# A change to a kernel

A Trainium2 kernel in raw Bass. Each change is traced through the code before it is run; then its result is given, and at the end why.

## The inputs

From the reference program:

~~~python
D_MODEL = 1024
BATCH = 1
SEQ = 256
DEPTH = 2
N_MIXERS = 2
DIFF_HEAD_DIM = 64
DIFF_HEADS = D_MODEL // (2 * DIFF_HEAD_DIM)
MOBA_HEAD_DIM = 64
MOBA_HEADS = D_MODEL // MOBA_HEAD_DIM
MOBA_BLOCK = 256
MOBA_TOPK = 3
Q_BLOCK = 128
MOBA_Q_CHUNK = 16
D_FF = 2816
N_EXPERTS = 8
TOP_K_EXPERTS = 2
D_EXPERT = 3584
NORM_EPS = 1e-6
SUBLN_EPS = 1e-5
N_DIFF_LAYERS = (DEPTH + 1) // 2
N_MOBA_LAYERS = DEPTH // 2
kernel_name = 'hybrid_diffattn_moba_moe_trunk'
_drawn_inputs = setup_inputs
def setup_inputs(seed: int = 0) -> dict:
    key = jax.random.key(seed)
    ks = jax.random.split(key, 18)
    D = D_MODEL
    nrm = jax.random.normal
    return {
        'x': nrm(ks[0], (BATCH, SEQ, D), jnp.float32),
        'norm_mix': 1.0 + 0.02 * nrm(ks[1], (DEPTH, D), jnp.float32),
        'norm_ffn': 1.0 + 0.02 * nrm(ks[2], (DEPTH, D), jnp.float32),
        'diff_w_qkv': nrm(ks[3], (N_DIFF_LAYERS, D, 3 * D), jnp.float32) * D ** -0.5,
        'diff_w_o': nrm(ks[4], (N_DIFF_LAYERS, D, D), jnp.float32) * D ** -0.5,
        'diff_lambda': 0.1 * nrm(ks[5], (N_DIFF_LAYERS, 4, DIFF_HEAD_DIM), jnp.float32),
        'diff_subln': 1.0 + 0.02 * nrm(ks[6], (N_DIFF_LAYERS, 2 * DIFF_HEAD_DIM), jnp.float32),
        'moba_w_qkv': nrm(ks[7], (N_MOBA_LAYERS, D, 3 * D), jnp.float32) * D ** -0.5,
        'moba_w_o': nrm(ks[8], (N_MOBA_LAYERS, D, D), jnp.float32) * D ** -0.5,
        'ffn_w_gate': nrm(ks[9], (N_DIFF_LAYERS, D, D_FF), jnp.float32) * D ** -0.5,
        'ffn_w_up': nrm(ks[10], (N_DIFF_LAYERS, D, D_FF), jnp.float32) * D ** -0.5,
        'ffn_w_down': nrm(ks[11], (N_DIFF_LAYERS, D_FF, D), jnp.float32) * D_FF ** -0.5,
        'moe_router': nrm(ks[12], (N_MOBA_LAYERS, D, N_EXPERTS), jnp.float32) * D ** -0.5,
        'moe_w_gate': nrm(ks[13], (N_MOBA_LAYERS, N_EXPERTS, D, D_EXPERT), jnp.float32) * D ** -0.5,
        'moe_w_up': nrm(ks[14], (N_MOBA_LAYERS, N_EXPERTS, D, D_EXPERT), jnp.float32) * D ** -0.5,
        'moe_w_down': nrm(ks[15], (N_MOBA_LAYERS, N_EXPERTS, D_EXPERT, D), jnp.float32) * D_EXPERT ** -0.5,
        'final_norm': 1.0 + 0.02 * nrm(ks[16], (D,), jnp.float32),
    }
def setup_inputs(seed=0):
    import zlib
    import numpy as np
    out = dict(_drawn_inputs(seed))
    spreads = {}
    factors = {}
    for name, (base, spread) in spreads.items():
        noise = np.random.default_rng([zlib.crc32(name.encode()), seed]).standard_normal(out[name].shape)
        drawn = base * np.exp(spread * noise) if base else spread * noise
        out[name] = __import__('jax').numpy.asarray(drawn.astype(out[name].dtype))
    for name, factor in factors.items():
        out[name] = (out[name] * factor).astype(out[name].dtype)
    return out
~~~

## The kernel

This version passes the check below. Parts that the changes do not touch are left out, as marked.

~~~python
import math
from contextlib import ExitStack
import numpy as np
import concourse.bass as bass
from concourse import mybir
F32 = mybir.dt.float32
F32R = mybir.dt.float32r
I32 = mybir.dt.int32
U32 = mybir.dt.uint32
ALU = mybir.AluOpType
ACT = mybir.ActivationFunctionType
AX = mybir.AxisListType
P = 128
GROUP = 512
RING = 7
# ... lines 16 to 18 left out
GS = 8
SLOT = GS * GROUP
BIG = 1e30
def trunk(nc, x, norm_mix, norm_ffn, diff_w_qkv, diff_w_o, diff_lambda, diff_subln, moba_w_qkv, moba_w_o,
          ffn_w_gate, ffn_w_up, ffn_w_down, moe_router, moe_w_gate, moe_w_up, moe_w_down, final_norm, out):
    _, T, D = x.shape
    TB = T // P
    KD = D // P
    FF = ffn_w_gate.shape[2]
    E, DE = moe_w_gate.shape[1], moe_w_gate.shape[3]
    W = 512
    NF = -(-FF // W)
    NE = DE // W
    FBW = W // P
# ... lines 33 to 45 left out
    QKV = [("qk", 0), ("v", 0), ("qk", 1), ("qk", 2), ("v", 1), ("qk", 3)]
# ... lines 47 to 49 left out
    for layer, (wqkv, wo) in enumerate(((diff_w_qkv, diff_w_o), (moba_w_qkv, moba_w_o))):
        first_slot["qkv", layer] = len(slots)
        for kind, j in QKV:
# ... lines 53 to 56 left out
        if layer == 0:
            first_slot["ffn", 0] = len(slots)
            width = [min(W, FF - c * W) for c in range(NF)]
# ... lines 60 to 69 left out
    NS = len(slots)
    paired = [s for s in range(NS) if len(slots[s][0].shape) == 4]
    full_at = [16 * sum(2 if b in paired else 1 for b in range(s % RING, s + 1, RING)) for s in range(NS)]
    first_group = [sum(g for _, g in slots[:s]) for s in range(NS + 1)]
    NG = first_group[NS]
# ... lines 75 to 93 left out
    item_slots = [("gate", 0, 1, 0), ("up", 0, 1, 0)]
# ... lines 95 to 98 left out
    item_slot = {key: j for j, key in enumerate(item_slots)}
    PAIRED = [(0, 1)] + [(c, 2) for c in range(1, NE, 2)]
    IS = len(item_slots)
    AHEAD_SLOTS = 2
    SHIFT = IS - AHEAD_SLOTS
    assert NE % 2
    IG = GS * IS
    KINDS = "sbsbsbs"
    LAST = len(KINDS)
# ... lines 108 to 126 stand in the diff
    with ExitStack() as ctx:
        def sb(name, shape, dt=F32, stack=ctx):
            return stack.enter_context(nc.sbuf_tensor(name, shape, dt))
        def sem(name):
            return ctx.enter_context(nc.semaphore(name))
        ring, wlo = [], []
        for slot in range(RING):
            raw = ExitStack()
            ring.append(sb(f"ring{slot}", [P, SLOT], F32, raw))
# ... lines 136 to 138 left out
        ahead = [sb("ahead0", [P, SLOT], F32, early)]
# ... lines 140 to 142 left out
        items = ExitStack()
# ... lines 144 to 149 left out
        items = ExitStack()
# ... lines 151 to 156 left out
        ident = sb("ident", [P, P])
        ones = sb("ones", [P, P])
        before = sb("before", [P, P])
# ... lines 160 to 192 left out
        hidT = sb("hidT", [P, FBW, T])
        early = ExitStack()
        ahead.append(sb("ahead1", [P, SLOT], F32, early))
        gain = ahead[1][:, 0:D]
        early.close()
        hhi = sb("hhi", [P, FBW, T], F32R)
        hlo = sb("hlo", [P, FBW, T], F32R)
        ihi = sb("ihi", [P, KD, P], F32R)
        ilo = sb("ilo", [P, KD, P], F32R)
        few_in = resT[:, KD - 2:KD, :].rearrange("p c (k t) -> p (c k) t", t=FEW)
        diagonals = sb("diagonals", [P, 2, 2, TB, P])
        spare = diagonals[:, :, :, :, :].rearrange("p w a b n -> p (w a b n)")
# ... lines 205 to 211 stand in the diff
        rs_of_slot = sb("rs_of_slot", [P, 1])
        ident_r = sb("ident_r", [P, P], F32R)
        rt_parts = sb("rt_parts", [P, KD, 2 * E], F32R)
        top = sb("top", [P, TB, E])
        top_at = sb("top_at", [P, TB, E], U32)
        logitT = sb("logitT", [2 * E, T])
# ... lines 218 to 221 left out
        key = sb("key", [P, E])
# ... lines 223 to 254 left out
        psA = ctx.enter_context(nc.psum_tensor("psA", [P, 2, W], F32))
        psB = ctx.enter_context(nc.psum_tensor("psB", [P, 2, W], F32))
        psY = ctx.enter_context(nc.psum_tensor("psY", [P, 4, W], F32))
# ... lines 258 to 263 left out
        slot_full = [sem(f"slot_full{r}") for r in range(RING)]
        piece_full = [[sem(f"piece_full{a}_{k}") for k in range(FBW - 1)] for a in range(2)]
        ahead_full = [sem(f"ahead_full{a}") for a in range(AHEAD_SLOTS)]
        hi_done = sem("hi_done")
        lo_done = sem("lo_done")
        group_used = sem("group_used")
# ... lines 270 to 322 left out
        logit_mm = sem("logit_mm")
# ... lines 324 to 329 left out
        pick_set = sem("pick_set")
        gather_mm = sem("gather_mm")
        ihi_done = sem("ihi_done")
        ilo_done = sem("ilo_done")
        rs_set = sem("rs_set")
        normed_set = sem("normed_set")
# ... lines 336 to 338 left out
        picks_set = sem("picks_set")
# ... lines 340 to 342 left out
        spread_T_mm = sem("spread_T_mm")
        spread_T_set = sem("spread_T_set")
# ... lines 345 to 351 left out
        m_silu = sem("m_silu")
        m_hid = sem("m_hid")
        m_hidT = sem("m_hidT")
        m_hhi = sem("m_hhi")
# ... lines 356 to 376 left out
        def blocks(t, first, n):
            return t[:, first:first + n, :].rearrange("p k t -> p (k t)")
# ... lines 379 to 390 left out
        def part_of(t, s, g, size=1):
# ... lines 392 to 409 left out
        def out_row(tb):
            return blocks(resT, tb * KD // TB, KD // TB)
        def n_items(eng):
            eng.wait_ge(table_set, 1)
            return eng.value_load(extra[0:1, 0:1], min_val=0, max_val=MAX_ITEMS - E) + E
        def is_ahead(i, j):
            return isinstance(i, int) and i == 0 and RING <= j < RING + AHEAD_SLOTS
        def ring_at(i, j):
# ... lines 418 to 430 stand in the diff
            return not isinstance(i, int) or i >= LAST or i in FEW_AT
        def few_before(i):
            return sum(1 for a in FEW_AT if a < i)
        def split_at(i, m):
            return used_at(i - few_before(i), m)
        def hi_free(i, m):
            if m < HL:
                return used_at(0, GS * (RING + 1)) if i == BIG_AT[0] else used_at(i - 2, IG + m + 2 - HL)
            return used_at(i, m + 2 - HL)
# ... lines 440 to 445 left out
        def y_parts(i):
            if few(i):
                return [blocks(resT, 4, 2)]
            return [out_row(0)[:, half * W:(half + 1) * W] for half in range(2)]
        def scatters(i):
            if not isinstance(i, int) or i >= LAST:
                return {SCATTER_AT[a]: (i - 1, 2 * a, 2 * a + 2) for a in range(2)}
            if not i or i in BIG_AT:
                return {}
            return {SCATTER_AT[a]: (i - 2 + a // 2, a % 2 * 2, a % 2 * 2 + 2) for a in range(4)}
        def scattered(i):
# ... lines 457 to 464 stand in the diff
            return ap.rearrange("q (g p) -> q g p", p=P)
        def rows_of(i):
            return FEW if few(i) else P
        ATTN = [1, 4]
        TURNS = {0: 0, 1: 4, 4: 8}
        GAIN_ROW = (0, 2 * KD, KD, 3 * KD)
        NORM_OF = {0: 0, 2: 1, 3: 2}
# ... lines 472 to 490 left out
        def _(sp):
            for tb in range(TB):
                sp.dma_start(rowbuf[:, tb, :], x[0, tb * P:(tb + 1) * P, :]).then_inc(x_in[tb], 16)
            for s, (src, groups) in enumerate(slots):
                if s == 2:
                    sp.dma_start(lam, diff_lambda[0].partition_broadcast(P)).then_inc(lam_in, 16)
                    sp.dma_start(rt[:, :, :], moe_router[0].rearrange("(k p) e -> p k e", p=P)).then_inc(router_in, 16)
                if s >= RING:
                    sp.wait_ge(group_used, first_group[s - RING + 1])
                dst = ring[s % RING][:, 0:groups * GROUP]
                if s in paired:
                    dst = dst.rearrange("p (k a n) -> p k a n", a=2, n=T)
                    first = 0
                    if s == 0:
                        for j in range(3):
                            ks = slice(2 * j, 2 * j + 2)
                            for a in range(2):
                                sp.dma_start(dst[:, ks, a, :], src[:, ks, a, :]).then_inc(head_in[j], 16)
                        first = 6
                    for a in range(2):
                        sp.dma_start(dst[:, first:, a, :], src[:, first:, a, :]).then_inc(slot_full[s % RING], 16)
                else:
                    dst = dst.rearrange("p (k n) -> p k n", n=src.shape[2])
# ... lines 514 to 557 stand in the diff
                e = sp.value_load(extra[0:1, 1 + i:2 + i], min_val=0, max_val=E - 1)
                item(i, e)
            n = n_items(sp)
            with sp.Fori(LAST, n) as i:
                e = sp.value_load(extra[0:1, bass.ds(i + 1, 1)], min_val=0, max_val=E - 1)
                item(i, e)
            sp.dma_start(gain, final_norm.partition_broadcast(P)).then_inc(gain_in, 16)
            for tb in range(TB):
                sp.wait_ge(out_rows, tb + 1)
                sp.dma_start(out[0, tb * P:(tb + 1) * P, W:D], out_row(tb)[:, W:D]).then_inc(stored, 16)
            sp.wait_ge(stored, 16 * 2 * TB)
        @block.scalar
        def _(act):
            split = [0]
            def split_to(n):
                n = min(-(-n // lo_piece(n)) * lo_piece(n), NG)
                while split[0] < n:
                    m, size = split[0], hi_piece(split[0])
# ... lines 576 to 578 left out
                    elif s == 0 or g == 0:
                        act.wait_ge(slot_full[s % RING], full_at[s])
                    if m >= HL:
                        act.wait_ge(group_used, m + size - HL)
                    nc.scalar.copy(hi_of(m, size), part_of(ring, s, g, size)).then_inc(hi_done, size)
                    split[0] += size
            def squares(b, q):
# ... lines 586 to 591 left out
                part = raw_sq[q if b == 0 else min(q, 1)]
                nc.scalar.activation(part, blocks(resT, 2 * q, 2), ACT.Square, scale=D ** -0.5).then_inc(sq_done, 1)
            def normed_hi(b, q):
# ... lines 595 to 598 left out
                for a in range(2):
                    col = GAIN_ROW[NORM_OF[b]] + 2 * q + a
                    ins = nc.scalar.activation(xhi[:, 2 * q + a, :], raw_block(b, q)[:, a * T:(a + 1) * T], ACT.Copy,
                                               scale=gain_cols[:, col:col + 1])
                ins.then_inc(xhi_done, 1)
            def heads_hi(b, first, last):
                for q in range(first, last):
                    bank = turned(b, q)
                    act.wait_ge(turn_done, TURNS[b] + q + 1)
                    if b == 1:
                        ins = nc.scalar.activation(blocks(xhi, 2 * q, 2), bank, ACT.Copy,
                                                   scale=gain_cols[:, 4 * KD:4 * KD + 1])
# ... lines 611 to 665 left out
            for layer in range(2):
# ... lines 667 to 722 left out
                for c in range(NF):
# ... lines 724 to 727 left out
                    last = down_slot[c - 1] if 0 < c < NF - 1 else up_slot[c]
# ... lines 729 to 741 left out
            nc.scalar.copy(rt_parts[:, :, 0:E], rt[:, :, :]).then_inc(rt_split, 1)
            nc.scalar.copy(ident_r[:, :], ident[:, :])
            nc.scalar.copy(count[:, 0, :], ones[:, :])
            nc.scalar.copy(count[:, 1, :], before[:, :]).then_inc(count_set, 1)
            def item_split(i, first, last):
                for m in range(first, last, 2):
                    j, g = m // GS, m % GS
                    if g == 0:
                        act.wait_ge(slot_full[ring_at(i, j)], slot_landed(i, j))
                    act.wait_ge(group_used, hi_free(i, m))
                    nc.scalar.copy(hi_of(NG + m, 2), item_part(ring, j, g, 2)).then_inc(hi_done, 2)
            def gather_hi(i, q):
                act.wait_ge(gather_mm, 2 * i + (q + 1))
                for a in range(4):
                    k, col = 4 * q + a, GAIN_ROW[3] + 4 * q + a
                    if isinstance(i, int) and i == 0:
                        to, at = few_in[:, k, :], first_bank(q)[:, a * P:a * P + FEW]
                    elif few(i):
                        to, at = few_in[:, k, :], slot_bank(1)[:, a * P + q * FEW:a * P + (q + 1) * FEW]
                    else:
                        to, at = ihi[:, k, :], slot_bank(q)[:, a * P:(a + 1) * P]
                    ins = nc.scalar.activation(to, at, ACT.Copy, scale=gain_cols[:, col:col + 1])
                ins.then_inc(ihi_done, 1)
            def gather_few_rows(i):
                if few(i):
                    act.wait_ge(few_rows_mm, few_at(i))
                    nc.scalar.copy(few_rows_of, slot_bank(0)).then_inc(few_rows_set, 1)
# ... lines 769 to 779 stand in the diff
                n = TB * half + tb
                act.wait_ge(rowT_mm, n + 1)
                if n >= 2:
                    act.wait_ge(sq_done, 4 * 3 + n - 1)
                nc.scalar.activation(raw_sq[n % 2], row_bank(half, tb), ACT.Square, scale=D ** -0.5,
                                     accum_out=ssq[:, half, tb:tb + 1]).then_inc(sq_done, 1)
            split_to(NG)
# ... lines 787 to 795 left out
            act.wait_ge(logit_mm, 1)
            nc.scalar.copy(logitT[:, :], psA[0:2 * E, 0, 0:T]).then_inc(logitT_out, 1)
            act.wait_ge(rowT_mm, TB)
            nc.scalar.copy(rowbuf[:, :, 0:W], psY[:, 0:TB, :]).then_inc(rows_set, 1)
# ... lines 800 to 803 left out
            nc.scalar.copy(pos[:, TB, :], psB[:, 0, 0:E]).then_inc(pos_set, 1)
            act.wait_ge(pick_set, TB)
            nc.scalar.copy(pos[:, 0:TB, :], psA[:, 0, 0:TB * E].rearrange("p (b e) -> p b e", e=E)).then_inc(pos_set, 1)
            for q in range(2):
                gather_hi(0, q)
            def result(i):
                act.wait_ge(group_used, used_at(i, IG))
                if not isinstance(i, int) or i >= 2:
                    act.wait_ge(scatter_mm, scattered(i))
                parts = y_parts(i)
                for half, part in enumerate(parts):
                    nc.scalar.copy(part, psY[:, 0 if few(i) else half, :]).then_inc(y_out, 2 // len(parts))
            def few_rows(i):
# ... lines 817 to 840 stand in the diff
                if not few(i + 1):
                    item_split(i + 1, AHEAD // 2, AHEAD)
            def expert(i):
                done = AHEAD
                for j in range(IS):
                    stop = min(GS * (j + 1) + AHEAD + 2, IG)
# ... lines 847 to 852 left out
                    if j in GATE_END:
                        act.wait_ge(group_used, used_at(i, GS * (j + 1)))
                        c, wide = GATE_END[j]
                        for d in range(c, c + wide):
                            nc.scalar.activation(in_blocks(hid_of(d)), by_block(psA[:, half_of(d), :]), ACT.Silu).then_inc(m_silu, 1)
# ... lines 858 to 868 left out
            for part, (half, tb) in enumerate(PARTS):
                act.wait_ge(scatter_mm, 4 * n + (part - 3))
                nc.scalar.activation((rowbuf[:, 1, :] if tb else squares_of)[:, half * W:(half + 1) * W], sum_bank(half, tb),
                                     ACT.Square, scale=D ** -0.5, accum_out=ssq[:, half, tb:tb + 1]).then_inc(ssq_done, 1)
            for tb in range(TB):
                act.wait_ge(rstd_done, tb + 1)
                act.wait_ge(out_gained, PARTS.index((0, tb)) + 1)
                part = out_row(tb)[:, 0:W]
# ... lines 877 to 1081 left out
        def _(dve):
# ... lines 1083 to 1365 left out
            for tb in range(TB):
                nc.vector.tensor_scalar(pick[:, tb, :].rearrange("p (a n) -> p a n", a=2), repeat(slotno[:, 0:FEW], 1, 2),
                                        psA[:, 0, tb * E:tb * E + 1], f(member[:, tb, 0:1]),
                                        ALU.is_equal, ALU.mult).then_inc(pick_set, 1)
# ... lines 1370 to 1373 left out
            def gather_lo(i, q, bank):
                dve.wait_ge(ihi_done, 2 * i + (q + 1))
                for a in range(4):
                    k, col = 4 * q + a, GAIN_ROW[3] + 4 * q + a
                    nc.vector.scalar_tensor_tensor(
                        out=ilo[:, k, :], in0=bank[:, a * P:(a + 1) * P], scalar=gain_cols[:, col:col + 1],
                        in1=f(ihi[:, k, :]), op0=ALU.mult, op1=ALU.subtract).then_inc(ilo_done, 1)
            def hidden_lo(i, c):
                dve.wait_ge(m_hhi, i * NE + (c + 1))
                nc.vector.tensor_tensor(hlo[:, :, place_of(c)], psB[:, half_of(c), :].rearrange("p (b t) -> p b t", t=P),
                                        f(hhi[:, :, place_of(c)]), ALU.subtract).then_inc(m_hlo, 1)
            def add_rows(i, first, last):
                for part in range(first, last):
                    half, tb = PARTS[part]
                    dve.wait_ge(scatter_mm, 4 * i + (part + 1))
                    r = rowbuf[:, tb, half * W:(half + 1) * W]
                    nc.vector.tensor_tensor(r, slot_bank(half), r, ALU.add).then_inc(add_done, 1)
# ... lines 1391 to 1407 stand in the diff
                    item_halve(i + 1, 0, AHEAD // 2)
                    item_halve(i + 1, AHEAD // 2, AHEAD - 2, 2)
            def expert(i):
                gather_lo(i, 1, slot_bank(1))
                item_halve(i, AHEAD - 2, AHEAD, 2)
                done = AHEAD
                for j in range(IS):
                    stop = min(GS * (j + 1) + AHEAD, IG)
# ... lines 1416 to 1419 left out
                    if j in UP_END:
                        dve.wait_ge(group_used, used_at(i, GS * (j + 1)))
                        c, wide = UP_END[j]
                        for d in range(c, c + wide):
                            dve.wait_ge(m_silu, i * NE + (d + 1))
                            nc.vector.tensor_tensor(in_blocks(hid_of(d)), by_block(psB[:, half_of(d), :]), in_blocks(hid_of(d)),
                                                    ALU.mult).then_inc(m_hid, 1)
# ... lines 1427 to 1435 left out
            for half, tb in PARTS:
                dve.wait_ge(scatter_mm, 4 * n + (PARTS.index((1, tb)) - 3))
                dve.wait_ge(ssq_done, PARTS.index((half, tb)) + 1)
                cs = slice(half * W, (half + 1) * W)
                nc.vector.tensor_tensor(out_row(tb)[:, cs], sum_bank(half, tb), gain[:, cs], ALU.mult).then_inc(out_gained, 1)
            for tb in range(TB):
                dve.wait_ge(rstd_done, tb + 1)
                dve.wait_ge(out_gained, PARTS.index((1, tb)) + 1)
                part = out_row(tb)[:, W:D]
                nc.vector.tensor_scalar(part, part, rstd[:, 1, tb:tb + 1], None, ALU.mult).then_inc(out_rows, 1)
        @block.tensor
        def _(pe):
            mm = nc.tensor.matmul
# ... lines 1449 to 1713 left out
            def gather_rows(i, q):
                if q == 0:
                    pe.wait_ge(normed_set, 1)
                    pe.wait_ge(picks_set, i)
                    if not isinstance(i, int) or i >= 3:
                        pe.wait_ge(add_done, scattered(i - 1))
                if few(i):
                    if q == 0:
                        for tb in range(TB):
                            for half in range(2):
                                ins = mm(slot_bank(0)[half * FEW:(half + 1) * FEW, :], pick[:, tb, 0:FEW],
                                         normed[:, tb, half * W:(half + 1) * W], start=tb == 0, stop=tb == TB - 1)
                        ins.then_inc(few_rows_mm, 1)
                    else:
                        pe.wait_ge(few_rows_set, few_at(i))
                        for a in range(4):
                            ins = nc.tensor.transpose(slot_bank(1)[:, a * P:(a + 1) * P], few_rows_of[:, a * P:(a + 1) * P],
                                                      ident[:, :])
                        ins.then_inc(gather_mm, 2)
                else:
                    for tb in range(TB):
                        for k in range(4 * q, 4 * q + 4):
                            ins = mm(slot_bank(q)[:, (k % 4) * P:(k % 4 + 1) * P], normed[:, tb, k * P:(k + 1) * P], pick[:, tb, :],
                                     start=tb == 0 and k % 4 == 0, stop=tb == TB - 1, skip_group_check=True)
                    ins.then_inc(gather_mm, 1)
            def spread_T():
                pe.wait_ge(diagonals_set, 1)
                for what in range(2):
                    for a in range(2):
                        for tb in range(TB):
                            at = (a * TB + tb) * P
                            ins = mm(psY[:, 2 + what, at:at + P], ones[:, :], diagonals[:, what, a, tb, :], start=True, stop=True)
                ins.then_inc(spread_T_mm, 1)
            def scatter(i, first, last):
# ... lines 1748 to 1751 left out
                for half, tb in PARTS[first:last]:
                    cs = slice(tb * P, (tb + 1) * P)
                    if few(i):
                        rows = slice(half * FEW, (half + 1) * FEW)
                        s_, y = spread[rows, cs], y_parts(i)[0][rows, :]
                    else:
                        s_, y = spread[:, cs], y_parts(i)[half]
                    mm(slot_bank(half), s_, y, start=True, stop=True).then_inc(scatter_mm, 1)
            def hidden_turn(i, c):
                pe.wait_ge(m_hid, i * NE + (c + 1))
# ... lines 1762 to 1817 stand in the diff
                    pe.wait_ge(m_silu, i * NE + c)
                if kind == "up" and c and part == 0:
                    pe.wait_ge(m_hlo, hlo_at(i, c - 1))
                if kind == "down" and c == 0:
                    pe.wait_ge(y_out, 2 * i)
                if kind == "down":
                    pe.wait_ge(m_hlo, hlo_at(i, c))
                for g in range(GS):
                    m = GS * j + g
# ... lines 1827 to 1836 left out
                    else:
# ... lines 1838 to 1840 left out
                        ps = (psA if kind == "gate" else psB)[:, half, :]
                        ins = three(ps, ihi[:, k, :], ilo[:, k, :], wh, wl, k == 0, k == KD - 1)
                    if g % 2:
                        ins.then_inc(group_used, 2)
# ... lines 1845 to 1850 left out
            for tb in range(TB):
                ins = mm(psB[:, 1, 0:1], pick[:, tb, :], rstd[:, 0, tb:tb + 1], start=tb == 0, stop=tb == TB - 1)
            ins.then_inc(norm_mm, 1)
            def expert(i):
                for j in range(IS):
                    item_slot_products(i, j)
                    for c in TURN_AFTER.get(j, []):
                        hidden_turn(i, c)
            def start_sum(i, half, tb):
# ... lines 1860 to 1885 stand in the diff
                else:
                    expert(i)
            n = n_items(pe)
            with pe.Fori(LAST, n) as i:
                few_rows(i)
            pe.wait_ge(spread_set, n)
            pe.wait_ge(y_out, 2 * n)
            for half, tb in PARTS:
                rows = slice(half * FEW, (half + 1) * FEW)
                mm(sum_bank(half, tb), spread[rows, tb * P:(tb + 1) * P], y_parts(n - 1)[0][rows, :], start=False, stop=True,
                   skip_group_check=True).then_inc(scatter_mm, 1)
_INS = ["x", "norm_mix", "norm_ffn", "diff_w_qkv", "diff_w_o", "diff_lambda", "diff_subln", "moba_w_qkv", "moba_w_o",
        "ffn_w_gate", "ffn_w_up", "ffn_w_down", "moe_router", "moe_w_gate", "moe_w_up", "moe_w_down", "final_norm"]
def kernel(**inputs):
# ... lines 1900 to 1903 left out
    for name in _INS:
        a = np.ascontiguousarray(inputs[name])
        arrays[f"in_{name}"] = a
        args.append(nc.dram_tensor(f"in_{name}", a.shape, mybir.dt.from_np(a.dtype), kind="ExternalInput").ap())
    args.append(nc.dram_tensor("out", inputs["x"].shape, F32, kind="ExternalOutput").ap())
    trunk(nc, *args)
    return run_bass_kernel_spmd(nc, [arrays], core_ids=[0]).results[0]["out"]
~~~

## The check

Each version is built for the chip and then run in the instruction-level simulator with its race detector on. The run must end, and the outputs must be finite and agree with the reference within bounds. A version can fail by a data race, a semaphore race, a deadlock, NaN or inf, wrong values, a read of memory that it has not written, or a refusal by the build. The simulator fills memory that was never written with NaN and refuses most reads of bytes that still belong to an earlier tile.

## Change 1, to the kernel above

~~~diff
--- before.py
+++ after.py
@@ -108,19 +108,67 @@
     FEW = P // 2
     BIG_AT = [i for i in range(LAST) if KINDS[i] == "b"]
     FEW_AT = [i for i in range(E) if i not in BIG_AT]
-    FEW_HALF = W // 2
+    UNITS_OF = [(0, 3), (3, 4)]
+    few_slots = []
+    for u, (c, n) in enumerate(UNITS_OF):
+        few_slots += [(kind, u, part) for kind in ("gate", "up") for part in range(n)]
+    for u, (c, n) in enumerate(UNITS_OF):
+        few_slots += [("down", u, part) for part in range(n)]
+    few_slot = {key: j for j, key in enumerate(few_slots)}
+    FEW_END = [[few_slot[kind, u, n - 1] + 1 for u, (c, n) in enumerate(UNITS_OF)] for kind in ("gate", "up")]
+    FEW_TURN = {few_slot["gate", 1, 0]: 0, few_slot["down", 0, 0]: 1}
+    assert len(few_slots) == IS and sum(n for c, n in UNITS_OF) == NE
     MAX_ITEMS = E + 5
-    END_GATHER = [item_slot["gate", 5, 2, 0], item_slot["down", 3, 1, 0]]
-    SUM_AT = {item_slot["gate", 5, 2, 1]: (1, 0), item_slot["up", 5, 2, 0]: (0, 1), item_slot["up", 5, 2, 1]: (1, 1),
-              item_slot["down", 4, 1, 0]: (0, 0)}
+    END_GATHER = [few_slot["down", 0, 1], few_slot["down", 0, 2]]
+    SUM_AT = {few_slot["up", 1, 1]: (1, 0), few_slot["up", 1, 2]: (0, 0), few_slot["up", 1, 3]: (0, 1),
+              few_slot["down", 1, 0]: (1, 1)}
     BIG_GATHER = [GS * (IS - 2), GS * (IS - 1) + 2]
-    FEW_GATHER = [GS * (IS - 3), GS * (IS - 2)]
     GATE_END = {item_slot["gate", c, wide, wide - 1]: (c, wide) for c, wide in PAIRED}
     UP_END = {item_slot["up", c, wide, wide - 1]: (c, wide) for c, wide in PAIRED}
     TURN_AFTER = {item_slot["gate", 1, 2, 0]: [0], item_slot["down", 0, 1, 0]: [1, 2]}
     TURN_AFTER.update({item_slot["down", c - 2, 1, 0]: [c] for c in range(3, NE)})
-    SPREAD_AT = item_slot["gate", 5, 2, 0]
-    SCATTER_AT = [item_slot[kind, c, 2, 0] for c in (3, 5) for kind in ("gate", "up")]
+    SPREAD_AT = few_slot["up", 1, 3]
+    SCATTER_AT = [few_slot[at] for at in (("gate", 1, 0), ("gate", 1, 2), ("up", 1, 2), ("up", 1, 3))]
+    def row_parts(u, part):
+        n, at, parts = UNITS_OF[u][1], 0, []
+        while at < GS:
+            k, q = divmod(GS * part + at, n)
+            size = min(n - q, GS - at)
+            parts.append((k, q, size, at))
+            at += size
+        return parts
+    def row_runs(u, part):
+        n, runs = UNITS_OF[u][1], []
+        for k, q, size, at in row_parts(u, part):
+            if size == n and runs and runs[-1][3] == n:
+                runs[-1][1] += 1
+            else:
+                runs.append([k, 1, q, size, at])
+        return runs
+    def column_parts(u, part):
+        n, parts = UNITS_OF[u][1], []
+        width = n * W // 2
+        for k, q, size, at in row_parts(u, part):
+            edges = {q * W, (q + size) * W} | {x for half in range(2) for b in range(2)
+                                               for x in [half * width + b * W] if q * W < x < (q + size) * W}
+            edges = sorted(edges)
+            here = []
+            for a, b in zip(edges, edges[1:]):
+                half, col = divmod(a, width)
+                here.append((k, col // W, half, col % W, b - a, at * W + a - q * W))
+            parts += sorted(here)
+        return parts
+    def down_rows(u, part):
+        n = UNITS_OF[u][1]
+        return [divmod(FBW * part + a, 2 * n) for a in range(FBW)]
+    def down_runs(u, part):
+        runs = []
+        for a, (half, g) in enumerate(down_rows(u, part)):
+            if runs and runs[-1][0] == half:
+                runs[-1][2] += 1
+            else:
+                runs.append([half, g, 1, a])
+        return runs
     assert LAST == E - 1 and FEW_AT[0] == 0 and len(FEW_AT) == 5
     assert IS % RING == 0 and IG % HL == 0 and all(g == GS for _, g in slots[-RING:])
     assert NG % 4 == 0 and all(g % 4 == 0 for _, g in slots)
@@ -205,7 +253,8 @@
         few_rows_of = spare[:, 0:W]
         spread = spare[:, W:W + T]
         squares_of = sb("squares_of", [P, D])
-        few_hid = squares_of[:, :].rearrange("p (c k t) -> p c k t", k=FBW, t=P)
+        few_hid = [squares_of[:, 0:6 * P].rearrange("p (k t) -> p k t", t=P),
+                   hidT[:, :, :].rearrange("p b (a t) -> p (b a) t", t=P)]
         pick = sb("pick", [P, TB, P])
         pickT = sb("pickT", [P, T], F32R)
         sum_parts = sb("sum_parts", [2 * E, E])
@@ -418,13 +467,23 @@
             if not isinstance(i, int) or i:
                 return (NS + SHIFT + j) % RING
             return (NS + (j if j < RING else j - AHEAD_SLOTS)) % RING
+        def transfers(i, j):
+            if not few(i):
+                return 1
+            kind, u, part = few_slots[j]
+            if kind == "down":
+                return 1 if not isinstance(i, int) and j >= IS - 2 else len(down_runs(u, part))
+            return len(row_runs(u, part))
         def slot_landed(i, j):
             r = ring_at(i, j)
             last = max(s for s in range(NS) if s % RING == r)
-            if isinstance(i, int) and i == 0:
-                return full_at[last] + 16 * ((j if j < RING else j - AHEAD_SLOTS) // RING + 1)
-            in_first = sum(1 for n in range(SHIFT) if (NS + n) % RING == r)
-            return (i - 1) * (16 * IS // RING) + full_at[last] + 16 * (in_first + j // RING + 1)
+            static = i if isinstance(i, int) else LAST
+            n = sum(transfers(a, b) for a in range(static) for b in range(IS) if ring_at(a, b) == r and not is_ahead(a, b))
+            n += sum(transfers(i, b) for b in range(j + 1) if ring_at(i, b) == r and not is_ahead(i, b))
+            if isinstance(i, int):
+                return full_at[last] + 16 * n
+            each = sum(transfers(i, b) for b in range(IS) if ring_at(i, b) == r)
+            return (i - (LAST - 1)) * (16 * each) + (full_at[last] + 16 * (n - each))
         def used_at(i, m):
             return i * IG + (NG + m)
         def few(i):
@@ -457,8 +516,12 @@
             return 4 * (i - 1 if isinstance(i, int) and i in BIG_AT else i)
         def sum_bank(half, tb):
             return psY[:, 1 + half, :] if tb else psA[:, half, :]
-        def few_act(n):
-            return blocks(hidT, n % 2 * 2, 2)[:, 0:PAIRED[n][1] * FEW_HALF]
+        def few_wide(u):
+            return UNITS_OF[u][1] * W // 2
+        def few_cols(ps, u):
+            return ps[:, :, :].rearrange("p b n -> p (b n)")[:, 0:few_wide(u)]
+        def few_act(u):
+            return hidT[:, :, :].rearrange("p b n -> p (b n)")[:, 0:few_wide(u)]
         def by_block(ap):
             return ap.rearrange("q (p g) -> q g p", p=P)
         def in_blocks(ap):
@@ -514,44 +577,59 @@
                     sp.dma_start(dst, src).then_inc(slot_full[s % RING], 16)
             used_past = sp.alloc_register("used_past")
             sp.reg_mov(used_past, NG + GS * (1 - RING))
-            def load(i, j, dst, src):
-                if is_ahead(i, j):
-                    sp.dma_start(dst, src).then_inc(ahead_full[j - RING], 16)
-                    return
-                sp.wait_ge(group_used, used_past)
-                sp.dma_start(dst, src).then_inc(slot_full[ring_at(i, j)], 16)
-                sp.reg_add(used_past, used_past, GS)
-            def load_pieces(i, j, dst, src):
-                sp.wait_ge(group_used, used_past)
-                for k in range(FBW):
-                    landed = piece_full[j - IS + 2][k] if k < FBW - 1 else slot_full[ring_at(i, j)]
-                    sp.dma_start(dst[:, k * D:(k + 1) * D], src[:, k * D:(k + 1) * D]).then_inc(landed, 16)
-                sp.reg_add(used_past, used_past, GS)
-            def item(i, e):
+            def big_item(i, e):
                 for j, (kind, c, wide, part) in enumerate(item_slots):
-                    first = isinstance(i, int) and i == 0
-                    if first and j == RING:
-                        sp.wait_ge(group_used, NG)
-                    if first and j == RING + 1:
-                        sp.wait_ge(logit_mm, 1)
-                    if first and j == 2 * RING + AHEAD_SLOTS:
-                        sp.reg_add(used_past, used_past, GS * AHEAD_SLOTS)
                     if kind == "down":
-                        src = moe_w_down[0][e, c * W:(c + 1) * W, :]
-                        if few(i) and c == 0:
-                            src = src.rearrange("(h p g) n -> p h (g n)", p=P, g=2)
-                        else:
-                            src = src.rearrange("(p g) n -> p (g n)", p=P)
+                        src = moe_w_down[0][e, c * W:(c + 1) * W, :].rearrange("(p g) n -> p (g n)", p=P)
                     else:
                         w, rows = moe_w_gate if kind == "gate" else moe_w_up, D // wide
                         src = w[0][e, part * rows:(part + 1) * rows, c * W:(c + wide) * W].rearrange("(k p) n -> p k n", p=P)
-                    dst = (ahead[j - RING] if is_ahead(i, j) else ring[ring_at(i, j)])[:, :]
+                    dst = ring[ring_at(i, j)][:, :]
                     if len(src.shape) == 3:
                         dst = dst.rearrange("p (k n) -> p k n", n=src.shape[2])
-                    if j >= IS - 2 and not isinstance(i, int):
-                        load_pieces(i, j, dst, src)
+                    sp.wait_ge(group_used, used_past)
+                    sp.dma_start(dst, src).then_inc(slot_full[ring_at(i, j)], 16)
+                    sp.reg_add(used_past, used_past, GS)
+            def few_columns(e, kind, u, part, dst, landed):
+                c, n = UNITS_OF[u]
+                w = moe_w_gate if kind == "gate" else moe_w_up
+                src = w[0][e, :, c * W:(c + n) * W].rearrange("(k p) n -> p k n", p=P)
+                for k, rows, q, size, at in row_runs(u, part):
+                    to = dst[:, at * W:(at + rows * size) * W].rearrange("p (k n) -> p k n", k=rows)
+                    sp.dma_start(to, src[:, k:k + rows, q * W:(q + size) * W]).then_inc(landed, 16)
+            def few_down(e, u, part, half):
+                c, n = UNITS_OF[u]
+                first = c * W + half * few_wide(u)
+                return moe_w_down[0][e, first:first + few_wide(u), :].rearrange("(p g) n -> p (g n)", p=P)
+            def few_item(i, e):
+                for j, (kind, u, part) in enumerate(few_slots):
+                    if isinstance(i, int) and i == 0 and j == RING:
+                        sp.wait_ge(group_used, NG)
+                    if isinstance(i, int) and i == 0 and j == RING + 1:
+                        sp.wait_ge(logit_mm, 1)
+                    if isinstance(i, int) and i == 0 and j == 2 * RING + AHEAD_SLOTS:
+                        sp.reg_add(used_past, used_past, GS * AHEAD_SLOTS)
+                    if is_ahead(i, j):
+                        few_columns(e, kind, u, part, ahead[j - RING], ahead_full[j - RING])
+                        continue
+                    dst, landed = ring[ring_at(i, j)], slot_full[ring_at(i, j)]
+                    sp.wait_ge(group_used, used_past)
+                    if kind != "down":
+                        few_columns(e, kind, u, part, dst, landed)
+                    elif not isinstance(i, int) and j >= IS - 2:
+                        for a, (half, g) in enumerate(down_rows(u, part)):
+                            sp.dma_start(dst[:, a * D:(a + 1) * D], few_down(e, u, part, half)[:, g * D:(g + 1) * D]).then_inc(
+                                piece_full[j - IS + 2][a] if a < FBW - 1 else landed, 16)
                     else:
-                        load(i, j, dst, src)
+                        for half, g, rows, a in down_runs(u, part):
+                            sp.dma_start(dst[:, a * D:(a + rows) * D],
+                                         few_down(e, u, part, half)[:, g * D:(g + rows) * D]).then_inc(landed, 16)
+                    sp.reg_add(used_past, used_past, GS)
+            def item(i, e):
+                if few(i):
+                    few_item(i, e)
+                else:
+                    big_item(i, e)
             item(0, 0)
             sp.wait_ge(table_set, 1)
             for i in range(1, LAST):
@@ -769,11 +847,10 @@
             def hidden_hi(i, c):
                 act.wait_ge(m_hidT, i * NE + (c + 1))
                 nc.scalar.copy(hhi[:, :, place_of(c)], psB[:, half_of(c), :].rearrange("p (b t) -> p b t", t=P)).then_inc(m_hhi, 1)
-            def few_hidden(i, n):
-                c, wide = PAIRED[n]
-                act.wait_ge(m_hidT, i * NE + (c + wide))
-                nc.scalar.copy(few_hid[:, n % 2, 0:2 * wide, :],
-                               psB[:, 1, 0:wide * FEW_HALF].rearrange("p (b t) -> p b t", t=P)).then_inc(m_hhi, wide)
+            def few_hidden(i, u):
+                c, n = UNITS_OF[u]
+                act.wait_ge(m_hidT, i * NE + (c + n))
+                nc.scalar.copy(few_hid[u], few_cols(psB, u).rearrange("p (b t) -> p b t", t=P)).then_inc(m_hhi, n)
             def raw_hi(first, n):
                 nc.scalar.copy(T_part(0, first, n), blocks(resT, first, n)).then_inc(thi_done, n)
             def row_square(half, tb):
@@ -817,24 +894,18 @@
                 first = isinstance(i, int) and i == 0
                 if first:
                     act.wait_ge(rs_set, 1)
-                for n, (c, wide) in enumerate(PAIRED):
-                    if first and n == 3:
+                for u, (c, n) in enumerate(UNITS_OF):
+                    act.wait_ge(group_used, used_at(i, GS * FEW_END[0][u]))
+                    nc.scalar.activation(in_blocks(few_act(u)), by_block(few_cols(psA, u)), ACT.Silu,
+                                         scale=rs_of_slot[:, 0:1] if first else 1.0).then_inc(m_silu, n)
+                    if first and u:
                         act.wait_ge(spread_T_mm, 1)
                         nc.scalar.copy(row_and_weight[:, :, :, :].rearrange("p w a t -> p (w a t)"),
                                        psY[:, 2:4, :].rearrange("p b n -> p (b n)")).then_inc(spread_T_set, 1)
-                    act.wait_ge(group_used, used_at(i, GS * (item_slot["gate", c, wide, wide - 1] + 1)))
-                    nc.scalar.activation(in_blocks(few_act(n)), by_block(psA[:, 0, 0:wide * FEW_HALF]), ACT.Silu,
-                                         scale=rs_of_slot[:, 0:1] if first else 1.0).then_inc(m_silu, wide)
-                    if not isinstance(i, int) and n == 3:
-                        for q in range(2):
-                            gather_hi(i + 1, q)
-                    few_hidden(i, n)
-                    if not isinstance(i, int) and n == 2:
-                        gather_few_rows(i + 1)
-                if isinstance(i, int):
-                    gather_few_rows(i + 1)
-                    for q in range(2):
-                        gather_hi(i + 1, q)
+                    few_hidden(i, u)
+                gather_few_rows(i + 1)
+                for q in range(2):
+                    gather_hi(i + 1, q)
                 if not few(i + 1):
                     item_split(i + 1, 0, AHEAD // 2)
                 result(i)
@@ -1391,17 +1462,17 @@
             dve.wait_ge(norm_mm, 4)
             nc.vector.tensor_copy(rs_of_slot[:, :], psB[:, 1, 0:1]).then_inc(rs_set, 1)
             def few_rows(i):
-                for n, (c, wide) in enumerate(PAIRED):
-                    dve.wait_ge(m_silu, i * NE + (c + wide))
-                    dve.wait_ge(group_used, used_at(i, GS * (item_slot["up", c, wide, wide - 1] + 1)))
-                    up_, act_ = by_block(psB[:, 0, 0:wide * FEW_HALF]), in_blocks(few_act(n))
+                for u, (c, n) in enumerate(UNITS_OF):
+                    dve.wait_ge(m_silu, i * NE + (c + n))
+                    dve.wait_ge(group_used, used_at(i, GS * FEW_END[1][u]))
+                    up_, act_ = by_block(few_cols(psB, u)), in_blocks(few_act(u))
                     if isinstance(i, int) and i == 0:
                         nc.vector.scalar_tensor_tensor(out=act_, in0=up_, scalar=rs_of_slot[:, 0:1], in1=act_,
-                                                       op0=ALU.mult, op1=ALU.mult).then_inc(m_hid, wide)
+                                                       op0=ALU.mult, op1=ALU.mult).then_inc(m_hid, n)
                         continue
-                    nc.vector.tensor_tensor(act_, up_, act_, ALU.mult).then_inc(m_hid, wide)
-                    for at, what in scatters(i).items():
-                        if n in (1, 2) and (at < SPREAD_AT) == (n == 1):
+                    nc.vector.tensor_tensor(act_, up_, act_, ALU.mult).then_inc(m_hid, n)
+                    if u == 0:
+                        for what in scatters(i).values():
                             add_rows(*what)
                 if not few(i + 1):
                     gather_lo(i + 1, 0, slot_bank(0))
@@ -1762,56 +1833,54 @@
                 for fb in range(FBW):
                     ins = nc.tensor.transpose(psB[:, half_of(c), fb * P:(fb + 1) * P], hid_of(c)[:, fb * P:(fb + 1) * P], ident[:, :])
                 ins.then_inc(m_hidT, 1)
-            def few_turn(i, n):
-                c, wide = PAIRED[n]
-                pe.wait_ge(m_hid, i * NE + (c + wide))
-                for fb in range(2 * wide):
-                    ins = nc.tensor.transpose(psB[:, 1, fb * P:(fb + 1) * P], few_act(n)[:, fb * P:(fb + 1) * P], ident[:, :])
-                ins.then_inc(m_hidT, wide)
+            def few_turn(i, u):
+                c, n = UNITS_OF[u]
+                pe.wait_ge(m_hid, i * NE + (c + n))
+                for fb in range(2 * n):
+                    ins = nc.tensor.transpose(few_cols(psB, u)[:, fb * P:(fb + 1) * P], few_act(u)[:, fb * P:(fb + 1) * P],
+                                              ident[:, :])
+                ins.then_inc(m_hidT, n)
+            def few_columns(i, kind, u, part, raw):
+                for n, (k, bank, half, to, size, at) in enumerate(column_parts(u, part)):
+                    if kind == "gate" and u == 0 and (part == 0 and n == 0 or k == KD // 2 and bank == half == 0 and not to):
+                        pe.wait_ge(ihi_done, 2 * i + k // (KD // 2) + 1)
+                    ins = mm((psA if kind == "gate" else psB)[half * FEW:(half + 1) * FEW, bank, to:to + size], few_in[:, k, :],
+                             raw[:, at:at + size], start=k == 0, stop=k == KD - 1, skip_group_check=True)
+                ins.then_inc(group_used, GS)
+            def few_down(i, j, u, part, raw):
+                for a, (left, g) in enumerate(down_rows(u, part)):
+                    if not isinstance(i, int) and j >= IS - 2:
+                        if a < FBW - 1:
+                            pe.wait_ge(piece_full[j - IS + 2][a], 16 * (i - (LAST - 1)))
+                        else:
+                            pe.wait_ge(slot_full[ring_at(i, j)], slot_landed(i, j))
+                    for half in range(2):
+                        ins = mm(psY[half * FEW:(half + 1) * FEW, 0, :], few_hid[u][:, g, left * FEW:(left + 1) * FEW],
+                                 raw[:, a * D + half * W:a * D + (half + 1) * W], start=u == part == a == 0,
+                                 stop=j == IS - 1 and a == FBW - 1)
+                ins.then_inc(group_used, GS)
             def few_products(i, j):
-                kind, c, wide, part = item_slots[j]
-                raw = ahead[j - RING] if is_ahead(i, j) else ring[ring_at(i, j)]
-                if kind == "gate" and c and part == 0:
+                kind, u, part = few_slots[j]
+                c, n = UNITS_OF[u]
+                raw = (ahead[j - RING] if is_ahead(i, j) else ring[ring_at(i, j)])[:, :]
+                if kind == "gate" and u and part == 0:
                     pe.wait_ge(m_silu, i * NE + c)
-                if kind == "down" and c == 0 and (not isinstance(i, int) or i):
+                if kind == "up" and u and part == 0:
+                    pe.wait_ge(m_hhi, i * NE + c)
+                if kind == "up" and u == part == 0 and isinstance(i, int) and i == 0:
+                    pe.wait_ge(rs_set, 1)
+                if kind == "down" and u == part == 0 and (not isinstance(i, int) or i):
                     pe.wait_ge(y_out, 2 * i)
                 if kind == "down":
-                    pe.wait_ge(m_hhi, i * NE + (c + 1))
-                pieces = j >= IS - 2 and not isinstance(i, int)
+                    pe.wait_ge(m_hhi, i * NE + (c + n))
                 if is_ahead(i, j):
-                    pe.wait_ge(ahead_full[j - RING], 16)
-                elif not pieces:
+                    pe.wait_ge(ahead_full[j - RING], 16 * len(row_runs(u, part)))
+                elif isinstance(i, int) or j < IS - 2:
                     pe.wait_ge(slot_full[ring_at(i, j)], slot_landed(i, j))
-                for g in range(GS):
-                    m = GS * j + g
-                    if pieces and g % 2 == 0:
-                        if g // 2 < FBW - 1:
-                            pe.wait_ge(piece_full[j - IS + 2][g // 2], 16 * (i - (LAST - 1)))
-                        else:
-                            pe.wait_ge(slot_full[ring_at(i, j)], slot_landed(i, j))
-                    if isinstance(i, int) and m in FEW_GATHER:
-                        gather_rows(i + 1, FEW_GATHER.index(m))
-                    if j == 0 and g % 4 == 0:
-                        pe.wait_ge(ihi_done, 2 * i + g // 4 + 1)
-                    at = raw[:, g * GROUP:(g + 1) * GROUP]
-                    if kind == "down":
-                        k, half = g // 2, g % 2
-                        if c == 0:
-                            x = few_hid[:, 0, k % 2, k // 2 * FEW:(k // 2 + 1) * FEW]
-                        else:
-                            x = few_hid[:, (c + 1) // 2 % 2, k, (c + 1) % 2 * FEW:((c + 1) % 2 + 1) * FEW]
-                        ins = mm(psY[half * FEW:(half + 1) * FEW, 0, :], x, at, start=c == 0 and k == 0,
-                                 stop=c == NE - 1 and k == FBW - 1)
-                    elif wide == 1:
-                        ps = psA if kind == "gate" else psB
-                        for half in range(2):
-                            ins = mm(ps[half * FEW:(half + 1) * FEW, 0, 0:FEW_HALF], few_in[:, g, :],
-                                     at[:, half * FEW_HALF:(half + 1) * FEW_HALF], start=g == 0, stop=g == KD - 1)
-                    else:
-                        ps, k, half = psA if kind == "gate" else psB, part * KD // 2 + g // 2, g % 2
-                        ins = mm(ps[half * FEW:(half + 1) * FEW, 0, :], few_in[:, k, :], at, start=k == 0, stop=k == KD - 1)
-                    if g % 2:
-                        ins.then_inc(group_used, 2)
+                if kind == "down":
+                    few_down(i, j, u, part, raw)
+                else:
+                    few_columns(i, kind, u, part, raw)
             def item_slot_products(i, j):
                 kind, c, wide, part = item_slots[j]
                 if kind == "gate" and c and part == 0:
@@ -1860,26 +1929,23 @@
                 pe.wait_ge(add_done, 4 * i)
                 if half and tb:
                     pe.wait_ge(few_rows_set, few_at(i + 1))
-                elif not half and not tb:
-                    pe.wait_ge(m_hid, i * NE + NE)
+                elif not tb:
+                    pe.wait_ge(m_silu, i * NE + NE)
                 mm(sum_bank(half, tb), ident[:, :], rowbuf[:, tb, half * W:(half + 1) * W], start=True, stop=False,
                    skip_group_check=True)
             def few_rows(i):
-                turns = {item_slot["gate", 1, 2, 0]: 0}
-                for n in range(1, len(PAIRED)):
-                    turns[item_slot["down", max(PAIRED[n][0] - 2, 0), 1, 0]] = n
                 for j in range(IS):
                     if j in scatters(i):
                         scatter(*scatters(i)[j])
                     if isinstance(i, int) and i == 0 and j == SPREAD_AT:
                         spread_T()
-                    if not isinstance(i, int) and j in END_GATHER:
+                    if j in END_GATHER:
                         gather_rows(i + 1, END_GATHER.index(j))
                     if not isinstance(i, int) and j in SUM_AT:
                         start_sum(i, *SUM_AT[j])
                     few_products(i, j)
-                    if j in turns:
-                        few_turn(i, turns[j])
+                    if j in FEW_TURN:
+                        few_turn(i, FEW_TURN[j])
             for i in range(LAST):
                 if few(i):
                     few_rows(i)
~~~

### Trace

1. Hunks in diff order.
   - Constants: `few_slots` replaces `item_slots` for few items. New `FEW_END`, `FEW_TURN`, `END_GATHER`, `SUM_AT`, `SPREAD_AT`, `SCATTER_AT`, and helpers cutting rows into runs and column pieces.
   - `few_hid` becomes two views: `squares_of[:, 0:768]` and all of `hidT`.
   - `transfers` and `slot_landed`: counts on `slot_full`.
   - `few_cols` and `few_act`: both banks of psA or psB, and hidT 0:768 or 0:1024.
   - SP: `big_item`, `few_item`, several DMAs per slot.
   - ACT `few_hidden` and `few_rows`: two units; the `spread_T_set` copy now stands after the second Silu; gathers stand at the end.
   - DVE `few_rows`: two units, adds after unit 0.
   - PE: `few_turn`, `few_columns`, `few_down`, `few_products`, `start_sum`, `few_rows`.

2. Numbers. NE=7, and the printed pairs and downs give IS=21. `few_slots`: gate u0 0-2, up u0 3-5, gate u1 6-9, up u1 10-13, down u0 14-16, down u1 17-20. So `FEW_END`=[[3,10],[6,14]], `FEW_TURN`={6:0,14:1}, `END_GATHER`=[15,16], `SCATTER_AT`=[6,8,12,13], `SUM_AT`={11:(1,0),12:(0,0),13:(0,1),17:(1,1)}.

3. Does every weight element land at its column? For u0 part 0 `row_parts` gives (0,0,3,0),(1,0,3,3),(2,0,2,6); part 1 starts with (2,2,1,0) and ends (5,0,1,7); part 2 has (5,1,2,0),(6,0,3,2),(7,0,3,5). A full row is cut at 512, 768, 1280 into half 0 bank 0, half 0 bank 1 (256 wide), half 1 bank 0, half 1 bank 1. Row k=2 cuts half 1 bank 0 at 256, and part 1 supplies the rest at `to`=256. Row k=0 is whole in part 0, so each bank and 64-partition half gets exactly one `start`. The Trainium skill's PSUM page makes that clear local to bank and quadrants, so the halves do not harm each other. Unit 1 has two whole rows per part. This is correct.

4. Down rows: `divmod(4*part + a, 6)` for u0 gives part 0 (0,0..3), part 1 (0,4),(0,5),(1,0),(1,1), part 2 (1,2..5). The source is `first = c*W + half*768`, "(p g) n", g=6. The Silu writes block g from column p*6+g through `by_block`, and the transpose puts p on partitions with half*64+slot along the free axis. `few_hid[u][:, g, left*FEW:...]` therefore meets row p*6+g of half `left`. It matches; u1 does the same with 8.

5. Do the semaphore totals agree? u0 columns need three runs in part 1 (k=2 remainder, k=3-4 merged, k=5) and two in parts 0 and 2; downs need one, or two for u0 part 1. SP issues by the same `row_runs` and `down_runs`. In the dynamic loop slots 19 and 20 put three pieces on `piece_full` and one on `slot_full`, as `transfers` returns 1. At i=7 the formula gives 16*each + full_at + 16*(n-each), which is full_at + 16n. `ahead_full` covers slots 7 and 8, one run each, and waits 16*1. A later DMA into a ring slot waits `used_past`, so no two slots fill one count together.

6. hidT now holds `few_act(0)`, `few_act(1)` and `few_hid[1]`. Silu 1 waits `group_used` through slot 9, and turn 0 is issued after slot 6; matmuls complete in order, so turn 0 has read. `few_hidden(i,1)` waits `m_hidT`, so turn 1 has read before hidT is overwritten. The next item's first Silu waits for its own gate slot (slot 2 in a few item, slot 0 in a big one), after the previous down products. Within the items, `squares_of` is rewritten only after the next turn 0. All ordered.

7. psA and psB across both banks. Gate u1 waits `m_silu` i*7+3; up u1 waits `m_hhi` i*7+3, hence the copy out of psB; turn 0 waits `m_hid` 3, turn 1 `m_hid` 7. Down u1 waits `m_hhi` 7 before the next item's up. In item 0 psB bank 1 holds the value read into `rs_of_slot`; up u0 part 0 waits `rs_set`. psA bank 1 is newly written at slot 0 after `ihi_done` 1 only. Whether `first_bank(1)` lies there is in left-out lines.

8. Dynamic sums. `start_sum` on psA at 11 and 12 waits `m_silu` i*7+7, so Silu 1 has read. At 13 psY bank 1 is free. At 17 psY bank 2 waits `few_rows_set`. The scatters at 6 and 8 precede, and DVE does their adds before mult u1, so `add_done` 4*i is reachable without turn 1. For item 2 the scatters at 12 and 13 also need nothing from mult u1. No cycle appears. At loop end psA and psY banks 1 and 2 keep the sums.

9. What of the moved spread copy? PE runs `spread_T()` before slot 13, writing `psY[:, 2 + what, ...]`. ACT reads `psY[:, 2:4, :]` after Silu 1. PE then runs slots 13 and 14, turn 1, and `gather_rows(1, 0)` at slot 15, writing `slot_bank(0)`. The definition is left out, but `start_sum` on psY bank 2 waits for the copy out of `slot_bank(0)`, so banks 2 and 3 are the likely slot banks. Before the change the copy preceded the fourth Silu, so its `m_silu`, through `m_hid` and the turn, put the copy before later PE work. Now turn 1 waits `m_hid` 7, which needs `m_silu` 7 from a Silu in front of the copy. Slot 14 waits `m_hhi` 3, also earlier. The waits left in the gather are `normed_set` 1 and `picks_set` 1.

10. Can those two close it? `row_and_weight` feeds the spread construction after `spread_T_set`, in left-out lines. If the engine that raises `picks_set` to 1 first waits `spread_T_set`, the gather is ordered; if it builds the pick first, the bank is written with the ACT read unordered. In time the copy has slots 13 and 14 to finish, so values would survive, but a race detector would object. The printed lines leave this open.

11. Other moves. Gathers at 15 and 16 for items 2, 4, 6 wait `add_done` scattered(i), covering 8, 16, 24, which equals the adds made. `gather_hi` rewrites `few_in` after slot 13's last reader. Where the next item is a few one, gather q=1 at slot 16 waits `few_rows_set`, which ACT reaches after `few_hidden(1)`, whose turn follows slot 14. ihi lies over ahead1, whose reader is slot 8. Nothing hangs.

12. Operands: Silu and the multiply read PSUM over two banks with one PSUM tensor input; the matmuls stay within one bank and at partitions 0 or 64; the matmul operands are float32. Legal.

13. Weighing: arithmetic, counts and hidT reuse close. The riskiest access is `gather_rows(1, 0)` into psY bank 2 against the moved ACT copy, possibly closed only by the hidden producer of `picks_set`; next is psA bank 1 in item 0. If either is open, the failure is a data race. With no printed line proving the fault, a narrow pass is forecast.

Verdict before the run: it passes the check (chance of passing: 57 in 100).

### Result

The version failed with a data race.

~~~text
PsumBankConflict: PSUM bank conflict (core 0): PE WRITE(psY) and the earlier Activation READ(psY) both use PSUM bank 6, partitions 0-31, and nothing orders them: the earlier instruction is Activation instruction #365 and engine PE is only synchronized with Activation instructions through #364.
Prior Instruction I-2045 : ACT TensorCopy wait:S[spread_T_mm]>=1 out=[dt.float32@row_and_weight_set:[[1024, 128], [1, 1024]]] in=[dt.float32@psY_set+1024:[[2048, 128], [1, 1024]]]  update:S[spread_T_set]++1
Current Instruction I-9117 :  PE Matmult wait:S[picks_set]>=1 out=[dt.float32@psY_set+1024:[[2048, 128], [1, 128]]] in=[dt.float32@pick_set:[[256, 128], [1, 128]], dt.float32@normed_set:[[2048, 128], [1, 128]]] start_tensor_calc=True stop_tensor_calc=False tile_size=(128, 128) tile_position=(0, 0) 
~~~

## Trying a fix

Step 9 found this, and step 10 left it open: PE, released by `picks_set` 1, writes psY bank 2 (the message's bank 6) without waiting for `spread_T_set`. Activation #365 is the moved copy. A wait in `gather_rows` orders both slot banks and leaves Silu 1 early.

~~~diff
--- before.py
+++ after.py
@@ -1787,4 +1787,6 @@
                     pe.wait_ge(normed_set, 1)
                     pe.wait_ge(picks_set, i)
+                    if isinstance(i, int) and i == 1:
+                        pe.wait_ge(spread_T_set, 1)
                     if not isinstance(i, int) or i >= 3:
                         pe.wait_ge(add_done, scattered(i - 1))
~~~

`spread_T_set` rises when the copy of psY banks 2 and 3 completes, so both gathers for item 1 follow it. The copy needs Silu 1, released by slot 9, and `spread_T_mm`, raised before slot 13; neither needs slot 15, so no cycle arises. No count or space changes. The remaining risk is a later conflict that this one hid, in the big items or the dynamic sums, where some waits are left out. Chance of passing: 80 in 100.

The patched version passed the check.

The run confirms that the wait closes the reported race and that no other fault shows behind it; the patched version was not run on a chip. It cures the fault: PE now waits for the increment of the copy itself, once, for item 1. The order is one the banks need, and no part of the change is given up. The copy could instead stand before the Silu of `u == 1`, which would then wait for `spread_T_mm`; no run tested that.

## Why change 1 failed

Two engines must not access one bank and quadrant at the same time, so a write by one must be ordered before or after a read by the other; the Trainium skill's PSUM page states this collision. Here the write replaces what the copy reads, so it must come after. The last Silu's increment, raised behind the copy, gave that order before the change. On real hardware an overlap raises `PSUM_COLLISION` and could return wrong data. DVE's multiply and turn 1's eight transposes lie between Silu 1 and the gather, but they do not wait for the copy, and no run shows whether the two accesses would overlap on a chip.

The trace in hindsight. Steps 9 and 10 found the exact pair and traced the lost protection correctly. Step 13 went wrong: it set the pair aside with "no printed line proving the fault" and forecast a pass. That left room for a producer of `picks_set` that waits for `spread_T_set`, though no printed line gives that order.

The printed code weighed the other way. The diff removed the one chain it shows, and `picks_set` guards `pick`, while the copy fills `row_and_weight`, which the names tie to the spread. Step 10's remark that slots 13 and 14 give the copy time bears on the values, not on order.

The trace's second doubt, psA bank 1 in item 0 (step 7), stands unchanged in the patched version, which passed. The counts in steps 2 to 5 recount correctly.

To carry over. When a PSUM read moves behind the increment that used to cover it, follow each later write by another engine to that bank and quadrant back to an increment on the read itself or on a later compute instruction or drain of the reading engine. If the printed waits give none, forecast the race.
